# A change to a kernel

A Trainium2 kernel in raw Bass. Each change is traced through the code before it is run; then its result is given, and at the end why.

## The inputs

From the reference program:

~~~python
D_MODEL = 2048
BATCH = 1
SEQ = 256
DEPTH = 1
GRID_W = 64
CTX_LEN = 256
EPS = 1e-6
F32 = jnp.float32
SSD_D_INNER = 2048
SSD_HEADDIM = 64
SSD_HEADS = SSD_D_INNER // SSD_HEADDIM
SSD_GROUPS = 4
SSD_STATE = 128
SSD_CHUNK = 128
SSD_CONV = 5
SSD_GN = SSD_GROUPS * SSD_STATE
SSD_XBC = SSD_D_INNER + 2 * SSD_GN
HY_WIDTH = 2048
HY_ORDER = 2
HY_SHORT = 3
HY_EMB = 33
HY_BANDS = (HY_EMB - 1) // 2
HY_FILTER_HIDDEN = 64
HY_DECAY_TARGET = 1e-2
HY_FAST_DECAY_PCT = 0.3
HY_SLOW_DECAY_PCT = 1.5
N_BRANCH = 2
COL_Z = 0
COL_XBC = COL_Z + SSD_D_INNER
COL_DT = COL_XBC + SSD_XBC
COL_HY = COL_DT + 2 * SSD_HEADS
COL_GATE = COL_HY + (HY_ORDER + 1) * HY_WIDTH
IN_COLS = COL_GATE + N_BRANCH * D_MODEL
MOE_GROUPS = 4
MOE_PER_GROUP = 4
MOE_EXPERTS = MOE_GROUPS * MOE_PER_GROUP
MOE_HIDDEN = 512
MOE_TOPK = 2
kernel_name = 'hybrid_ssd_hyena_hmoe_dit_block'
~~~

The reference program's inputs, by name, type and shape:

~~~text
x: float32 [1, 256, 2048]
c: float32 [1, 2048]
ctx: float32 [1, 256, 2048]
c_ctx: float32 [2048]
ada_w: float32 [1, 2048, 12288]
ada_b: float32 [1, 12288]
norm1_g: float32 [1, 2048]
w_in: float32 [1, 2048, 15424]
ssd_conv_w: float32 [1, 5, 3072]
ssd_conv_b: float32 [1, 3072]
ssd_dt_bias: float32 [1, 2, 32]
ssd_a_log: float32 [1, 2, 32]
ssd_d: float32 [1, 32]
ssd_norm_g: float32 [1, 2048]
w_ssd_out: float32 [1, 2048, 2048]
hy_conv_w: float32 [1, 3, 6144]
hy_conv_b: float32 [1, 6144]
hy_f_w1: float32 [1, 33, 64]
hy_f_b1: float32 [1, 64]
hy_f_freq1: float32 [1, 64]
hy_f_w2: float32 [1, 64, 64]
hy_f_b2: float32 [1, 64]
hy_f_freq2: float32 [1, 64]
hy_f_w3: float32 [1, 64, 8192]
hy_bias: float32 [1, 2, 2048]
w_hy_out: float32 [1, 2048, 2048]
gate_b: float32 [1, 4096]
w_o: float32 [1, 2048, 2048]
norm2_g: float32 [1, 2048]
moe_w_rg: float32 [1, 2048, 4]
moe_b_rg: float32 [1, 4]
moe_w_re: float32 [1, 2048, 16]
moe_b_re: float32 [1, 16]
moe_w_gate: float32 [1, 16, 2048, 512]
moe_w_up: float32 [1, 16, 2048, 512]
moe_w_down: float32 [1, 16, 512, 2048]
final_g: float32 [2048]
~~~

## The kernel

This version passes the check below. Parts that the changes do not touch are left out, as marked.

~~~python
import math
from contextlib import ExitStack
import numpy as np
import concourse.bass as bass
from concourse import mybir
F32 = mybir.dt.float32
F32R = mybir.dt.float32r
ACT = mybir.ActivationFunctionType
ALU = mybir.AluOpType
AX_X = mybir.AxisListType.X
ds = bass.ds
P = 128
D = 2048
L = 256
KT = D // P
# ... lines 16 to 20 left out
GH = HEADS // GROUPS
# ... lines 22 to 29 left out
FILT, EMB = 64, 33
EXPERTS, PER, HID = 16, 4, 512
MG = EXPERTS // PER
SUB = 1024
RAW, HL = 8, 4
# ... lines 35 to 68 left out
    at = L / 2 - 0.5 - n
# ... lines 70 to 88 left out
    def at(self, back=0):
# ... lines 90 to 102 left out
class Stream:
    def __init__(self, k, sem):
        self.k, self.done = k, 0
        self.full = [sem(f"raw_full{s}") for s in range(RAW)]
        self.w_used, self.hi_ready, self.lo_ready = sem("w_used"), sem("hi_ready"), sem("lo_ready")
        self.base = 0
    def slot(self, j, a):
        return self.k.raw[:, j % RAW, :].rearrange("p (a n) -> p a n", a=a)
    def hi(self, j, a):
        return self.k.w_hi[:, j % HL, :].rearrange("p (a n) -> p a n", a=a)
    def lo(self, j, a):
        return self.k.w_lo[:, j % HL, :].rearrange("p (a n) -> p a n", a=a)
    def load(self, sp, j, src):
        sp.dma_start(self.slot(j, src.shape[1]), src).then_inc(self.full[j % RAW], 16)
    def wait_full(self, eng, i, per, j):
        eng.wait_ge(self.full[j % RAW], i * (16 * per // RAW) + 16 * (self.done // RAW + j // RAW + 1))
    def feed(self, sp, iters, per, src, used, following, start=0):
        base = self.base if used is self.lo_ready else 0
        def one(i, last):
            for j in range(per):
                if last and j + RAW >= per and following is None:
                    continue
                sp.wait_ge(used, i * per + (j + 1 + base))
                if j + RAW < per:
                    self.load(sp, j, src(i, j + RAW))
                elif last:
                    self.load(sp, j, following(j + RAW - per))
                else:
                    self.load(sp, j, src(i + 1, j + RAW - per))
        if iters > 1:
            with sp.Fori(start, iters - 1) as i:
                one(i, False)
        one(iters - 1, True)
    def split_hi(self, act, i, per, j):
        self.wait_full(act, i, per, j)
        act.wait_ge(self.w_used, i * per + (j + 1 + self.base))
        act.activation(self.k.w_hi[:, j % HL, :], self.k.raw[:, j % RAW, :], ACT.Copy).then_inc(self.hi_ready, 1)
    def split_lo(self, dve, i, per, j):
        dve.wait_ge(self.hi_ready, i * per + (j + 1 + self.base))
        dve.tensor_tensor(self.k.w_lo[:, j % HL, :], self.k.raw[:, j % RAW, :],
                          self.k.w_hi[:, j % HL, :].bitcast(F32), ALU.subtract).then_inc(self.lo_ready, 1)
def mm3(pe, out, lhs, rhs, start, stop):
    pe.matmul(out, lhs[0], rhs[0], start=start, stop=False)
    pe.matmul(out, lhs[0], rhs[1], start=False, stop=False)
    return pe.matmul(out, lhs[1], rhs[0], start=False, stop=stop)
def build(nc, io, consts):
    ctx = ExitStack()
    with ctx:
        k = Box()
        addr = [(nc.sbuf_base + 63) // 64 * 64]
        end = nc.sbuf_usable_end
        def place(name, shape, dt=F32, at=None):
# ... lines 155 to 157 left out
            assert where + size <= end, (name, where + size - end)
# ... lines 159 to 171 left out
        k.psum = [ctx.enter_context(nc.psum_tensor(f"bank{b}", [P, 512], F32)) for b in range(8)]
        k.raw = place("raw", [P, RAW, SUB])
        k.w_hi = place("w_hi", [P, HL, SUB], F32R)
        k.w_lo = place("w_lo", [P, HL, SUB], F32R)
        h_both = place("h", [P, 2, 2, KT, L], F32R)
        k.h_hi, k.h_lo = h_both[:, 0], h_both[:, 1]
        for part, name in enumerate(("h_hi", "h_lo")):
# ... lines 179 to 183 left out
        k.modc = place("modc", [P, 2, KT, 2])
        k.cpad = place("cpad", [P, KT, 32])
        k.small = place("small", [P, 64])
        k.hmid = place("hmid", [P, L])
        free = addr[0]
        st = Stream(k, sem)
# ... lines 190 to 192 left out
        ada_w = wview(io["ada_w"][0])
        w_in = wview(io["w_in"][0])
        def ada_src(i, j):
            return ada_w[:, j // 2:j // 2 + 1, ds(i * D + (j % 2) * SUB, SUB)]
        def ada_strips(pe, bank, j, w):
            kt = j // 2
            for n in range(2):
                strip = 2 * (j % 2) + n
                mm = pe.matmul(bank[32 * strip:32 * strip + 32, :], k.cpad[:, kt, :], w[:, 0, n * 512:(n + 1) * 512],
# ... lines 202 to 209 left out
        def xbc_src(i, j):
            return col_src(w_in, COL_XBC, 512, i, j)
        def z_src(i, j):
            return row_src(w_in, 0, GC, i, j)
        toks = place("p1_toks", [P, 4, D], at=free)
        mrow = place("p1_mrow", [P, 2, 512], at=after("p1_toks"))
        rows = place("p1_rows", [P, VEC_SLOTS, P], at=after("p1_mrow"))
        junk = place("p1_junk", [P, D], at=k.where["h_hi"][0])
        feats = place("p1_feats", [EMB, 2 * L], at=after("p1_rows"))
        fw1 = place("p1_fw1", [EMB, FILT], at=after("p1_feats"))
        fw2 = place("p1_fw2", [P, FILT], at=after("p1_fw1"))
        fvec = place("p1_fvec", [P, 4], at=after("p1_fw2"))
        farg = place("p1_farg", [P, 2, L], at=after("p1_fvec"))
        full = place("p1_full", [P, 4, 512], at=k.where["p1_toks"][0])
        xt = place("p1_xt", [P, 2, KT, L], at=k.where["h_lo"][0])
# ... lines 225 to 228 left out
        wdt_s = place("p1_wdt_s", [P, KT, P], F32R, at=after("wdt"))
        assert after("p1_farg") <= k.where["wdt"][0]
        strip_sum = k.small[:, 16:18]
        s = Box()
        (s.in_rows, s.in_c, s.in_tok, s.in_small, s.colT, s.cols, s.cact, s.raw_used, s.mrow, s.mT, s.mod, s.act, s.h1mm, s.h1arg, s.hm, s.tokT, s.xt, s.fulls, s.hi, s.lo, s.norm,
# ... lines 234 to 247 stand in the diff
            @block.sync
            def _(sp):
                sp.dma_start(k.tri[:], consts["tri"]).then_inc(s.in_c, 16)
                for name, n in VEC_ROWS:
# ... lines 252 to 256 left out
                    while r < n:
                        g = VEC_AT[name] + r
                        m = min(n - r, P - g % P)
                        sp.dma_start(rows[g % P:g % P + m, g // P, :], src[r:r + m, :]
                                     ).then_inc(s.in_c if name in ("c", "c_ctx") else s.in_rows, 16)
                        r += m
# ... lines 263 to 275 stand in the diff
                pool.dma_start(toks[:, 0:TT, :], io["x"][0].rearrange("(t p) d -> p t d", p=P)).then_inc(s.in_tok, 16)
                pool.dma_start(toks[:, TT:2 * TT, :],
                               io["ctx"][0].rearrange("(t p) d -> p t d", p=P)).then_inc(s.in_tok, 16)
                pool.dma_start(feats[:], consts["feats"]).then_inc(s.in_small, 16)
                pool.dma_start(fw1[:], io["hy_f_w1"][0]).then_inc(s.in_small, 16)
                for half in range(2):
                    rows_ = slice(half * FILT, (half + 1) * FILT)
                    pool.dma_start(fw2[rows_, :], io["hy_f_w2"][0]).then_inc(s.in_small, 16)
                    for n, name in enumerate(["hy_f_b1", "hy_f_freq1", "hy_f_b2", "hy_f_freq2"]):
                        pool.dma_start(fvec[rows_, n:n + 1],
                                       io[name].rearrange("a m -> m a")).then_inc(s.in_small, 16)
                pool.dma_start(wdt[:], w_in[:, :, COL_DT:COL_HY]).then_inc(s.wdt, 16)
            @block.tensor
            def _(pe):
                pe.sem_inc(st.w_used, HL)
# ... lines 291 to 317 stand in the diff
                        pe.wait_ge(s.xt, kt - 3)
                    for t in range(4):
# ... lines 320 to 342 stand in the diff
                    pe.transpose(k.psum[5][:, g * P:g * P + m], rows[0:m, g, :],
                                 k.tri[0:m, 0, 0:m]).then_inc(s.colT, 1)
                pe.wait_ge(s.in_small, 16 * 12)
                for half in range(2):
# ... lines 347 to 386 stand in the diff
                        act.wait_ge(own.sem, own.at())
                    own.inc(act.activation(junk[:], toks[:, t, :], ACT.Square,
# ... lines 389 to 413 stand in the diff
            def _(dve):
                own = k.own
                dve.memset(k.cpad[:], 0.0).then_inc(s.cols, 1)
                dve.wait_ge(s.in_c, 48)
                dve.tensor_reduce(strip_sum, k.ident.rearrange("p (n m) -> p m n", m=32)[:, 0:2, :], AX_X,
                                  ALU.add).then_inc(s.cols, 1)
# ... lines 420 to 431 stand in the diff
                    own.own(dve, dve.tensor_scalar(farg[:, 1, :], farg[:, 0, :], 1.0 / (2 * math.pi), None, ALU.mult))
                    own.own(dve, dve.tensor_scalar(farg[:, 1, :], farg[:, 1, :], ROT, None, ALU.add))
                    own.own(dve, dve.tensor_scalar(farg[:, 1, :], farg[:, 1, :], -ROT, None, ALU.add))
                    own.own(dve, dve.scalar_tensor_tensor(out=farg[:, 0, :], in0=farg[:, 1, :], scalar=-6.28125,
                                                          in1=farg[:, 0, :], op0=ALU.mult, op1=ALU.add))
                    own.own(dve, dve.scalar_tensor_tensor(out=farg[:, 0, :], in0=farg[:, 1, :],
                                                          scalar=-(2 * math.pi - 6.28125),
# ... lines 439 to 445 stand in the diff
                dve.wait_ge(s.norm, 2)
                own.own(dve, dve.reciprocal(k.small[:, 12:16], k.small[:, 8:12]))
                for t in range(4):
                    ins = dve.tensor_scalar(toks[:, t, :], toks[:, t, :], k.small[:, 12 + t:13 + t], None, ALU.mult)
                    own.own(dve, ins)
                dve.sem_inc(s.norm, 2)
                dve.wait_ge(s.colT, 1 + VEC_SLOTS)
                dve.wait_ge(s.cact, 1)
                dve.tensor_copy(k.vcol[:, 0:VEC_N], k.psum[5][:, 0:VEC_N]).then_inc(s.cols, 1)
# ... lines 455 to 478 stand in the diff
                    if kt >= 4:
                        dve.wait_ge(s.lo, kt - 3)
                    for v in range(2):
                        dve.tensor_scalar(full[:, kt % 4, v * L:(v + 1) * L], xt[:, v, kt, :],
                                          k.modc[:, 1, kt, v:v + 1], k.modc[:, 0, kt, v:v + 1],
                                          ALU.mult, ALU.add).then_inc(s.fulls, 1)
                def lows(kt):
                    dve.wait_ge(s.fulls, 2 * kt + 2)
                    dve.wait_ge(s.hi, kt + 1)
# ... lines 488 to 505 stand in the diff
        acc = place("p2_acc", [P, 2, CH_XC], at=after("p2_pad"))
        dtr = place("p3_dt", [P, 4, 64], at=after("wdt") + 6 * 4 * GC)
        adr = place("p3_ad", [P, 4, 64], at=after("p3_dt"))
# ... lines 509 to 520 left out
        with nc.Block() as block:
            @block.sync
            def _(sp):
                sp.dma_start(bc[:, 0:2, :], io["ssd_dt_bias"].rearrange("a b h -> a (b h)")[0]
                             .partition_broadcast(P).rearrange("p (b h) -> p b h", b=2)).then_inc(s.bc, 16)
                sp.dma_start(bc[:, 2:4, :], io["ssd_a_log"].rearrange("a b h -> a (b h)")[0]
                             .partition_broadcast(P).rearrange("p (b h) -> p b h", b=2)).then_inc(s.bc, 16)
                sp.dma_start(bc[:, 4, :], io["ssd_d"][0].partition_broadcast(P)).then_inc(s.bc, 16)
                st.feed(sp, 6, 8, xbc_src, st.lo_ready, lambda j: ada_src(2, j), start=1)
# ... lines 530 to 534 left out
            def _(pe):
# ... lines 536 to 543 left out
                def decay_sums():
# ... lines 545 to 547 left out
                    def total(n, d, *terms):
                        for m, (table, t) in enumerate(terms):
# ... lines 550 to 563 left out
                    for d, (first, second) in enumerate(((3, 2), (2, 3))):
                        pe.matmul(whole[:, d, :], k.ones, a[:, first, d, :], start=True, stop=False)
                        mm = pe.matmul(whole[:, d, :], k.ones, a[:, second, d, :], start=False, stop=True)
                    mm.then_inc(s.sums, 1)
                def project(i, p, both, between):
                    pe.wait_ge(s.padded, i * 4 + 2 * p + 2)
                    n = 512 if both else L
                    for q in range(4):
                        j = 4 * p + q
                        pe.wait_ge(st.lo_ready, i * 8 + j + 1 + st.base)
                        for c in range(2):
                            for kk in range(4):
                                kt = 4 * q + kk
                                w = (st.hi(j, 4)[:, kk, c * P:(c + 1) * P], st.lo(j, 4)[:, kk, c * P:(c + 1) * P])
                                h = ((k.h_hi[:, :, kt, :], k.h_lo[:, :, kt, :]) if both else
                                     (k.h_hi[:, 0, kt, :], k.h_lo[:, 0, kt, :]))
                                mm = mm3(pe, k.psum[2 * p + c][:, 0:n], w, h, kt == 0, kt == KT - 1)
                        mm.then_inc(st.w_used, 1)
                        if q in between:
                            between[q]()
# ... lines 584 to 597 left out
                def body(i, first=False, last=False):
                    project(i, 0, not last, {0: step_tokens, 2: first_turn, 3: decay_sums} if first else {})
                    if not first:
                        turn(i - 1, 1)
                    project(i, 1, not last, {1: second_turn} if first else {})
                    if not last:
                        turn(i, 0)
                body(1, first=True)
# ... lines 606 to 609 left out
            def _(act):
# ... lines 611 to 613 left out
                def copy_out(i, p, both):
                    act.wait_ge(st.w_used, i * 8 + 4 * p + 4 + HL + st.base)
# ... lines 616 to 635 left out
                def softplus():
# ... lines 637 to 641 left out
                    act.activation(u4[:, 1, :], u4[:, 1, :], ACT.Exp, scale=-1.0).then_inc(s.act, 1)
# ... lines 643 to 662 left out
                act.wait_ge(st.w_used, 8 + HL)
# ... lines 664 to 682 left out
            def _(dve):
# ... lines 684 to 706 left out
                def tokens(i, p):
                    for c in range(2):
                        dve.wait_ge(s.turned, i * 4 + 2 * p + c + 5)
                        dve.tensor_copy(k.xb[:, :, ds(i * 512 + (2 * p + c) * P, P)],
                                        k.psum[4 + 2 * p + c][:].rearrange("p (t n) -> p t n", t=4)
                                        ).then_inc(s.tok_copied, 1)
# ... lines 713 to 810 left out
        with nc.Block() as block:
# ... lines 812 to 832 left out
            def _(pe):
                with pe.Fori(0, GROUPS) as g:
                    def ada(part):
                        if part == 0:
                            pe.wait_ge(s.ada_row, g + 1)
                        for j in range(4 * part, 4 * part + 4):
                            st.wait_full(pe, g, 32, j)
                            ada_strips(pe, k.psum[0], j, st.slot(j, 1)).then_inc(s.ada_used, 1)
# ... lines 841 to 893 left out
            def _(act):
                act.sem_inc(s.ada_row, 1)
                with act.Fori(0, GROUPS) as g:
                    act.wait_ge(s.ydone, g + 1)
                    act.activation(bgt[:], k.xbc_act[:, ds(g, 1), 0:L].rearrange("p a n -> p (a n)"), ACT.Copy)
                    act.activation(cgt[:], k.ct[:, ds(g, 1), :].rearrange("p a n -> p (a n)"),
                                   ACT.Copy).then_inc(s.staged, 1)
                    def spans_b(z):
                        if z >= 2:
                            act.wait_ge(s.between, g * 4 + z - 1)
                        for h in range(4):
                            col = 4 * (z % 2) + h + HEADS
                            ins = act.activation(spans[z % 2][:, 1, h, :], k.above, ACT.Copy,
                                                 scale=adr[:, z // 2, ds(g * GH + col, 1)])
# ... lines 908 to 924 left out
                    act.activation(arow[:], k.psum[0][:], ACT.Copy).then_inc(s.ada_row, 1)
# ... lines 926 to 1018 left out
        (z.gate, z.yz, z.sq, z.ms, z.root, z.scaled, z.turned, z.full, z.hi, z.lo, z.sig, z.kept, z.kept0) = sems(
# ... lines 1020 to 1064 left out
        (s.zeroed, s.tables, s.w3, s.decay, s.padded, s.summed, s.conved, s.folded, s.turned,
         s.tcopied, s.hgen, s.hmul, s.nabs, s.nadd, s.nsum, s.bfly, s.kmm, s.kcopy, s.umm, s.prod, s.vmm,
         s.z2, s.full, s.hi, s.merged, s.pool) = sems(
# ... lines 1068 to 1075 left out
        with nc.Block() as block:
# ... lines 1077 to 1080 left out
            def _(pool):
                pool.wait_ge(z.lo, GROUPS)
                pool.memset(pad[:], 0.0).then_inc(s.zeroed, 1)
                def load_filter(n):
# ... lines 1085 to 1087 left out
                    cols = slice((n // 2) * 512, (n // 2) * 512 + 512)
                    for b in range(2):
                        pool.dma_start(w3[b * FILT:(b + 1) * FILT, :], w3_d[:, o, b, cols]).then_inc(s.w3, 16)
                    pool.dma_start(brow[:], io["hy_bias"][0, o:o + 1, cols]).then_inc(s.w3, 16)
# ... lines 1092 to 1129 left out
            def _(pe):
                def z_round(i):
                    if i >= 2:
                        pe.wait_ge(z.gate, i - 1)
                    for j in range(8):
                        n = 8 * i + j
                        pe.wait_ge(st.lo_ready, n + 1 + st.base)
# ... lines 1137 to 1142 left out
                        mm.then_inc(st.w_used, 1)
                def z_turn(i):
                    pe.wait_ge(z.scaled, i + 1)
                    if i:
                        pe.wait_ge(z.full, i)
# ... lines 1148 to 1152 left out
                def quarter(n, q, banks, a):
                    pe.wait_ge(st.lo_ready, n + 1 + st.base)
                    for c in range(2):
                        for kk in range(4):
                            kt = 4 * q + kk
                            cols = slice(c * P, (c + 1) * P)
# ... lines 1159 to 1161 left out
                    mm.then_inc(st.w_used, 1)
                def out_slab(n):
# ... lines 1164 to 1170 left out
                    if b < 2:
                        pe.wait_ge(z.lo, q + 1)
# ... lines 1173 to 1186 left out
                def project(b):
                    if b >= 2:
                        pe.wait_ge(s.summed, min(b - 1, 24))
                    if b > 25:
                        pe.wait_ge(s.padded, b - 1)
                    for q in range(4):
                        j = HY0 + 4 * b + q
                        pe.wait_ge(st.lo_ready, j + 1 + st.base)
                        for c in range(2):
                            bank = k.psum[2 * (b % 2) + c]
                            for kk in range(4 if b < 24 else 0):
                                kt = 4 * q + kk
                                cols = slice(c * P, (c + 1) * P)
                                mm = pe.matmul(bank[:], st.hi(j, 4)[:, kk, cols], h_both[:, :, 0, kt, :],
                                               start=(kt == 0), stop=False)
                                mm = pe.matmul(bank[:, 0:L], st.lo(j, 4)[:, kk, cols], k.h_hi[:, 0, kt, :],
                                               start=False, stop=(kt == KT - 1))
                            for kk in range(0 if b < 24 else 4):
                                kt = 4 * q + kk
                                cols = slice(c * P, (c + 1) * P)
                                mm = mm3(pe, k.psum[2 * (b % 2) + c][:, 0:L],
                                         (st.hi(j, 4)[:, kk, cols], st.lo(j, 4)[:, kk, cols]),
                                         (k.h_hi[:, 0, kt, :], k.h_lo[:, 0, kt, :]), kt == 0, kt == KT - 1)
                        mm.then_inc(st.w_used, 1)
# ... lines 1211 to 1236 left out
                def turn(n):
                    pe.wait_ge(s.folded, n + 1)
                    if n % 2 == 0 and n:
                        pe.wait_ge(s.full, n // 2)
# ... lines 1241 to 1257 left out
                for i in range(5):
                    first, second = 2 * i - 2, 2 * i - 1
# ... lines 1260 to 1281 left out
            def _(act):
                def gate(i):
                    act.wait_ge(st.w_used, 8 * i + 8 + HL + st.base)
# ... lines 1285 to 1298 left out
                def z_highs(i):
                    act.wait_ge(z.full, i + 1)
                    act.activation(k.ys_hi[:, 4 * i:4 * i + 4, :], full4[:], ACT.Copy).then_inc(z.hi, 1)
                def first_gate():
                    act.wait_ge(st.w_used, GATE0 + 4 + HL + st.base)
                    for c in range(2):
                        bias = VEC_AT["gate_b"] + c
                        ins = act.activation(k.merged[:, c, :], k.psum[c][:, 0:L], ACT.Sigmoid,
                                             bias=k.vcol[:, bias:bias + 1])
                    ins.then_inc(z.sig, 1)
                def keep(b):
                    act.wait_ge(st.w_used, OUT0 + (8 if b == 1 else 4 * b + 4) + HL + st.base)
# ... lines 1311 to 1332 left out
                def copy_out(b):
                    act.wait_ge(st.w_used, HY0 + 4 * b + 4 + HL + st.base)
# ... lines 1335 to 1341 left out
                    else:
# ... lines 1343 to 1346 left out
                        for c in range(2):
                            bias = VEC_AT["gate_b"] + 2 * (g + 1) + c
                            ins = act.activation(v[:, 2 * (g % 2) + c, :], k.psum[2 * (b % 2) + c][:, 0:L], ACT.Sigmoid,
                                                 bias=k.vcol[:, bias:bias + 1])
# ... lines 1351 to 1354 left out
                def keep_spectrum(n):
                    for m in range(4):
                        act.wait_ge(s.kmm, 4 * n + m + 1)
                        act.activation(ktab[:, m, :], k.psum[6 + m % 2][:], ACT.Copy).then_inc(s.kcopy, 1)
# ... lines 1359 to 1365 left out
                def highs(i):
                    act.wait_ge(s.full, i + 1)
                    act.activation(k.ys_hi[:, 4 * i:4 * i + 4, :], x2[:], ACT.Copy).then_inc(s.hi, 1)
                for i in range(5):
                    first, second = 2 * i - 2, 2 * i - 1
# ... lines 1371 to 1394 left out
            def _(dve):
# ... lines 1396 to 1407 left out
                def z_lows(i):
                    dve.wait_ge(z.turned, i + 1)
                    if i:
                        dve.wait_ge(z.lo, i)
# ... lines 1412 to 1414 left out
                    ins.then_inc(z.full, 1)
                    dve.wait_ge(z.hi, i + 1)
                    dve.tensor_tensor(k.ys_lo[:, 4 * i:4 * i + 4, :], full4[:],
                                      k.ys_hi[:, 4 * i:4 * i + 4, :].bitcast(F32), ALU.subtract).then_inc(z.lo, 1)
                def first_out():
                    dve.wait_ge(z.sig, 1)
                    dve.wait_ge(st.w_used, OUT0 + 7 + HL + st.base)
# ... lines 1422 to 1443 left out
                def conv(b):
                    i, part, half = b // 6, b % 6 // 2, b % 2
# ... lines 1446 to 1455 left out
                    if i and part == 2:
                        dve.wait_ge(s.hi, i)
# ... lines 1458 to 1536 left out
                def lows(i):
                    dve.wait_ge(s.hi, i + 1)
                    own.own(dve, dve.tensor_tensor(k.ys_lo[:, 4 * i:4 * i + 4, :], x2[:],
                                                   k.ys_hi[:, 4 * i:4 * i + 4, :].bitcast(F32), ALU.subtract))
                for i in range(5):
                    first, second = 2 * i - 2, 2 * i - 1
                    for pp in range(lanes(i)):
                        b = 6 * i + pp
                        splits(b)
                        if i and pp == 5:
                            scaled(second, x2).then_inc(s.full, 1)
# ... lines 1548 to 1559 left out
                        if i and pp == 2:
                            scaled(first, x1).then_inc(s.z2, 1)
# ... lines 1562 to 1614 left out
        first = nc.alloc_sbuf_tensor_at("first", [P, MG], mybir.dt.int32, offset=after("halves8"))
# ... lines 1616 to 1632 left out
        (s.in_r, s.norm, s.h2, s.turned, s.xt, s.wrs, s.ones_mm, s.raw, s.diag, s.full, s.hi, s.lo,
         s.made, s.ract, s.first, s.picks, s.picked, s.gx, s.lt_hi, s.lt_lo, s.turnp) = sems(
# ... lines 1635 to 1678 left out
        def expert_src(n, base):
            kind, e, q = order[n - MOE0]
# ... lines 1681 to 1686 left out
        with nc.Block() as block:
            @block.sync
            def _(sp):
                for n in range(RAW, MOE0):
                    sp.wait_ge(st.lo_ready, n - RAW + 1 + st.base)
                    st.load(sp, n, hyo_src(n // 8, n % 8) if n < WO0 else wo_src((n - WO0) // 8, n % 8))
                sp.wait_ge(s.first, 1)
                base = [sp.value_load(first[0:1, 0:1], min_val=0, max_val=EXPERTS - PER)]
                for n in range(MOE0, MOE0 + 24 * EXPERTS):
                    if n == gate_slab(1, 0):
                        sp.wait_ge(s.first, 2)
                        base += [sp.value_load(first[0:1, q:q + 1], min_val=0, max_val=EXPERTS - PER)
                                 for q in range(1, MG)]
                    sp.wait_ge(st.lo_ready, n - RAW + 1 + st.base)
                    st.load(sp, n, expert_src(n, base))
                for t in range(TT):
                    sp.wait_ge(s.ready, t + 1)
                    sp.dma_start(io["out"][0, t * P:(t + 1) * P, :], k.x[:, t, :]).then_inc(s.stored, 16)
                sp.wait_ge(s.stored, 16 * TT)
            @block.gpsimd
            def _(pool):
# ... lines 1708 to 1720 left out
                pool.wait_ge(st.w_used, WO0 - 4 + HL + st.base)
                pool.dma_start(gt1[:], k.ada_rows[0:D].partition_broadcast(P)).then_inc(s.in_b, 16)
                pool.dma_start(k.x[:], io["x"][0].rearrange("(t p) d -> p t d", p=P)).then_inc(s.in_b, 16)
                pool.wait_ge(st.w_used, MOE0 + HL + st.base)
                pool.dma_start(gt2[:], k.ada_rows[3 * D:4 * D].partition_broadcast(P)).then_inc(s.in_g, 16)
# ... lines 1726 to 1728 left out
            def _(pe):
                for n in range(WO0):
# ... lines 1731 to 1735 left out
                    pe.wait_ge(st.lo_ready, n + 1 + st.base)
                    for c in range(2):
                        for kk in range(4):
# ... lines 1739 to 1741 left out
                            cols = slice(c * P, (c + 1) * P)
                            mm = mm3(pe, k.psum[2 * (j // 4) + c][:, 0:L],
                                     (st.hi(n, 4)[:, kk, cols], st.lo(n, 4)[:, kk, cols]), a, kt == 0, kt == KT - 1)
                    mm.then_inc(st.w_used, 1)
# ... lines 1746 to 1833 left out
                def project(e, slab, q, bank):
                    n = slab(e, q)
                    pe.wait_ge(st.lo_ready, n + 1 + st.base)
                    for kk in range(2):
                        kt = 2 * q + kk
                        w = (st.hi(n, 2)[:, kk, :], st.lo(n, 2)[:, kk, :])
                        if little(e):
                            mm = mm2(k.psum[bank][:], lt[:, kt, :], w, kt == 0, kt == KT - 1)
                            continue
                        for t in range(tiles_of(e)):
                            mm = mm3(pe, k.psum[bank + t][:], acts(e, kt, t), w, kt == 0, kt == KT - 1)
                    mm.then_inc(st.w_used, 1)
# ... lines 1846 to 1862 left out
                def down(e, j):
                    n, slab = j // 2, down_slab(e, j)
# ... lines 1865 to 1945 left out
            def _(act):
# ... lines 1947 to 1949 left out
                for n in range(WO0):
                    st.split_hi(act, 0, 0, n)
                    i, j = n // 8, n % 8
                    if j == 7:
# ... lines 1954 to 1956 left out
                        for c in range(2):
                            bias = VEC_AT["gate_b"] + KT + 2 * i + c
                            ins = act.activation(g7[:, c, :], k.psum[c][:, 0:L], ACT.Sigmoid,
                                                 bias=k.vcol[:, bias:bias + 1])
# ... lines 1961 to 1994 left out
                def picked_highs(kt):
# ... lines 1996 to 1998 left out
                    own_gx = act.activation(gx[:, kt % 2, :], k.psum[6 + kt % 2][:, 0:MID + SM], ACT.Identity,
                                            bias=cc[:, kt:kt + 1], scale=cc[:, KT + kt:KT + kt + 1])
# ... lines 2001 to 2031 left out
                def light_highs(q):
                    if q:
                        act.wait_ge(s.spread, 8 * q)
                    for n in range(4):
                        cols = slice(n * 512, (n + 1) * 512)
# ... lines 2037 to 2086 left out
            def _(dve):
# ... lines 2088 to 2124 left out
                def residual(i):
                    dve.wait_ge(st.w_used, WO0 + 8 * i + 8 + HL + st.base)
                    cols = slice(i * 512, (i + 1) * 512)
# ... lines 2128 to 2310 left out
                def add_up(e, n):
# ... lines 2312 to 2314 left out
                    cols = slice(n * 512, (n + 1) * 512)
# ... lines 2316 to 2320 left out
                    else:
                        for t in range(TT):
                            bank = k.psum[4 + 2 * (n % 2) + t]
# ... lines 2324 to 2328 left out
                def read_light(q):
                    for n in range(4):
                        cols = slice(n * 512, (n + 1) * 512)
# ... lines 2332 to 2334 left out
                def add_spread(q, n):
                    for t in range(TT):
# ... lines 2337 to 2340 left out
                        cols = k.macc[:, t, n * 512:(n + 1) * 512]
# ... lines 2342 to 2425 left out
def kernel(**inputs):
# ... lines 2427 to 2430 left out
    for name, value in inputs.items():
# ... lines 2432 to 2435 left out
        io[name] = nc.dram_tensor("in_" + name, a.shape, F32, kind="ExternalInput").ap()
# ... lines 2437 to 2439 left out
    io["out"] = nc.dram_tensor("out", (1, L, D), F32, kind="ExternalOutput").ap()
# ... lines 2441 to 2443 left out
~~~

## The check

Each version is built for the chip and then run in the instruction-level simulator with its race detector on. The run must end, and the outputs must be finite and agree with the reference within bounds. A version can fail by a data race, a semaphore race, a deadlock, NaN or inf, wrong values, a read of memory that it has not written, or a refusal by the build. The simulator fills memory that was never written with NaN and refuses most reads of bytes that still belong to an earlier tile.

## Change 1, to the kernel above

~~~diff
--- before.py
+++ after.py
@@ -234,14 +234,30 @@
          s.wdt, s.dt_hi, s.dt_lo) = sems(
             "p1", "in_rows", "in_c", "in_tok", "in_small", "colT", "cols", "cact", "raw_used", "mrow", "mT", "mod", "act",
             "h1mm", "h1arg", "hm", "tokT", "xt", "fulls", "hi", "lo", "norm", "wdt", "dt_hi", "dt_lo")
-        PER_GROUP, GROUPS1, AHEAD = 9, KT // 2, 3
+        AHEAD = 3
         k.steps_done = sem("p1_steps_done")
+        TILES1 = (4, 4, 4, 2, 2)
+        FIRST1 = (0, 4, 8, 12, 14)
+        LAST1 = len(TILES1) - 1
+        def slabs_of(g):
+            return 4 * TILES1[g]
+        MOD, PROJ = "mod", "proj"
+        order1 = [(MOD, 0, j) for j in range(slabs_of(0))]
+        for g in range(1, LAST1 + 1):
+            for m in range(2 * g - 2, 2 * g):
+                order1.append((PROJ, m, 0))
+            order1 += [(MOD, g, j) for j in range(slabs_of(g))]
+        place1 = {slab: n for n, slab in enumerate(order1)}
         def first_src(n):
-            g, r = n // PER_GROUP, n % PER_GROUP
-            if r == 0:
+            kind, g, j = order1[n]
+            if kind == PROJ:
                 return w_in[:, 2 * g:2 * g + 2, COL_XBC:COL_XBC + 512]
-            half, q = (r - 1) // 4, (r - 1) % 4
-            return ada_w[:, 4 * q:4 * q + 4, half * D + g * 256:half * D + (g + 1) * 256]
+            width, rows_ = TILES1[g] * P, SUB // (TILES1[g] * P)
+            half, q = j // (KT // rows_), j % (KT // rows_)
+            at = half * D + FIRST1[g] * P
+            return ada_w[:, rows_ * q:rows_ * (q + 1), at:at + width]
+        def mods_done(g, j):
+            return sum(slabs_of(a) for a in range(g)) + j + 1
         ROT = 1.5 * 2.0 ** 23
         st.done += 64
         with nc.Block() as block:
@@ -263,13 +279,13 @@
                     if name == "c_ctx":
                         for n in range(RAW):
                             st.load(sp, n, first_src(n))
-                for n in range(RAW, PER_GROUP * GROUPS1 + RAW):
-                    g, r = (n - RAW) // PER_GROUP, (n - RAW) % PER_GROUP
-                    if r == 0:
+                for n in range(RAW, len(order1) + RAW):
+                    kind, g, j = order1[n - RAW]
+                    if kind == PROJ:
                         sp.wait_ge(st.lo_ready, g + 1)
                     else:
-                        sp.wait_ge(s.raw_used, 8 * g + r)
-                    st.load(sp, n, first_src(n) if n < PER_GROUP * GROUPS1 else xbc_src(1, n - PER_GROUP * GROUPS1))
+                        sp.wait_ge(s.raw_used, mods_done(g, j))
+                    st.load(sp, n, first_src(n) if n < len(order1) else xbc_src(1, n - len(order1)))
             n_rows_dma = sum((VEC_AT[n] + m - 1) // P - VEC_AT[n] // P + 1 for n, m in VEC_ROWS[2:])
             @block.gpsimd
             def _(pool):
@@ -291,27 +307,30 @@
                 pe.wait_ge(s.in_c, 48)
                 pe.transpose(k.psum[4][:, 0:2 * KT], rows[0:2 * KT, 0, :], k.tri[0:2 * KT, 0, 0:2 * KT]).then_inc(s.colT, 1)
                 pe.wait_ge(s.cact, 1)
-                def ada(g):
-                    if g >= 2:
-                        pe.wait_ge(s.mrow, g - 1)
-                    bank = k.psum[4 + 2 * (g % 2)]
-                    for r in range(1, PER_GROUP):
-                        n = PER_GROUP * g + r
-                        half, q = (r - 1) // 4, (r - 1) % 4
+                def mods(g, first, end):
+                    for j in range(first, end):
+                        n = place1[MOD, g, j]
+                        width, rows_ = TILES1[g] * P, SUB // (TILES1[g] * P)
+                        half, q = j // (KT // rows_), j % (KT // rows_)
+                        if g and q == 0:
+                            pe.wait_ge(s.mrow, 2 * g - 1 + half)
                         pe.wait_ge(st.full[n % RAW], 16 * (n // RAW + 1))
-                        for m in range(4):
-                            mm = pe.matmul(bank[32 * m:32 * m + 32, half * 256:(half + 1) * 256], k.cpad[:, 4 * q + m, :],
-                                           st.slot(n, 4)[:, m, :], start=(q == 0), stop=(q == 3))
+                        for m in range(rows_):
+                            kt = rows_ * q + m
+                            mm = pe.matmul(k.psum[4 + 2 * half][32 * (kt % 4):32 * (kt % 4) + 32, 0:width], k.cpad[:, kt, :],
+                                           st.slot(n, rows_)[:, m, :], start=(kt < 4), stop=(kt >= KT - 4))
                         mm.then_inc(s.raw_used, 1)
                 def columns(g):
-                    pe.wait_ge(s.mrow, g + 1)
+                    pe.wait_ge(s.mrow, 2 * g + 2)
                     if g:
                         pe.wait_ge(s.mod, 2 * g - 1)
-                    if g in (0, 3):
+                    if g in (0, 2):
                         pe.wait_ge(s.h1arg, 2 if g else 1)
-                    for b in range(4):
-                        mm = pe.matmul(k.psum[7][:, g * 8 + 2 * b:g * 8 + 2 * b + 2], mrow[:, g % 2, b * P:(b + 1) * P],
-                                       strip_sum, start=True, stop=True)
+                    for half in range(2):
+                        for b in range(TILES1[g]):
+                            at = 4 * FIRST1[g] + 2 * (half * TILES1[g] + b)
+                            mm = pe.matmul(k.psum[7][:, at:at + 2], mrow[:, half, b * P:(b + 1) * P], strip_sum,
+                                           start=True, stop=True)
                     mm.then_inc(s.mT, 1)
                 def tokens(kt):
                     if kt >= 4:
@@ -320,23 +339,23 @@
                         tr = pe.transpose(k.psum[kt % 4][:, t * P:(t + 1) * P],
                                           toks[:, t, kt * P:(kt + 1) * P], k.ident)
                     tr.then_inc(s.tokT, 1)
-                def project(g):
-                    pe.wait_ge(st.lo_ready, g + 1)
-                    pe.wait_ge(s.lo, 2 * g + 2)
-                    for kk in range(2):
-                        kt = 2 * g + kk
-                        h = k.h_hi[:, :, kt, :], k.h_lo[:, :, kt, :]
-                        for c in range(4):
-                            cols = slice(c * P, (c + 1) * P)
-                            mm = mm3(pe, k.psum[c][:], (st.hi(g, 2)[:, kk, cols], st.lo(g, 2)[:, kk, cols]), h,
-                                     kt == 0, kt == KT - 1)
-                    mm.then_inc(st.w_used, 1)
-                    for kt in (2 * g, 2 * g + 1):
-                        pe.matmul(k.psum[5][:], wdt_s[:, kt, :], k.h_hi[:, :, kt, :], start=(kt == 0), stop=False)
-                        mm = pe.matmul(k.psum[5][:], wdt_s[:, kt, :], k.h_lo[:, :, kt, :], start=False, stop=(kt == KT - 1))
-                    if g == GROUPS1 - 1:
+                def project(kt):
+                    m, kk = kt // 2, kt % 2
+                    if kk == 0:
+                        pe.wait_ge(st.lo_ready, m + 1)
+                    pe.wait_ge(s.lo, kt + 1)
+                    h = k.h_hi[:, :, kt, :], k.h_lo[:, :, kt, :]
+                    for c in range(4):
+                        cols = slice(c * P, (c + 1) * P)
+                        mm = mm3(pe, k.psum[c][:], (st.hi(m, 2)[:, kk, cols], st.lo(m, 2)[:, kk, cols]), h,
+                                 kt == 0, kt == KT - 1)
+                    if kk == 1:
+                        mm.then_inc(st.w_used, 1)
+                    pe.matmul(k.psum[5][:], wdt_s[:, kt, :], k.h_hi[:, :, kt, :], start=(kt == 0), stop=False)
+                    mm = pe.matmul(k.psum[5][:], wdt_s[:, kt, :], k.h_lo[:, :, kt, :], start=False, stop=(kt == KT - 1))
+                    if kt == KT - 1:
                         mm.then_inc(k.steps_done, 1)
-                ada(0)
+                mods(0, 0, 12)
                 pe.wait_ge(s.in_rows, 16 * n_rows_dma)
                 for g in range(VEC_SLOTS):
                     m = min(P, VEC_N - g * P)
@@ -347,40 +366,73 @@
                     mm = pe.matmul(k.psum[7][half * FILT:(half + 1) * FILT, 256:512], fw1[:],
                                    feats[:, half * L:(half + 1) * L], start=True, stop=True)
                 mm.then_inc(s.h1mm, 1)
-                ada(1)
+                mods(0, 12, 16)
+                mods(1, 0, 1)
                 pe.wait_ge(s.norm, 4)
-                for kt in range(KT):
-                    tokens(kt)
+                for j in range(8):
+                    tokens(2 * j)
+                    tokens(2 * j + 1)
+                    mods(1, j + 1, j + 2)
                 columns(0)
+                mods(1, 9, 13)
                 pe.wait_ge(s.xt, KT)
                 pe.wait_ge(s.cols, 4)
                 pe.wait_ge(s.dt_lo, 1)
-                for g in range(2, GROUPS1):
-                    ada(g)
-                    columns(g - 1)
-                    project(g - 2)
-                    if g == 3:
-                        pe.wait_ge(s.hm, 1)
-                        pe.wait_ge(s.mod, 5)
-                        for half in range(2):
-                            rows_ = slice(half * FILT, (half + 1) * FILT)
-                            mm = pe.matmul(k.psum[7][rows_, 256:512], fw2[rows_, :], k.hmid[rows_, :], start=True, stop=True)
-                        mm.then_inc(s.h1mm, 1)
-                columns(GROUPS1 - 1)
-                project(GROUPS1 - 2)
-                project(GROUPS1 - 1)
+                project(0)
+                mods(1, 13, 16)
+                project(1)
+                mods(2, 0, 1)
+                columns(1)
+                project(2)
+                mods(2, 1, 3)
+                project(3)
+                for kt in range(4, 8):
+                    mods(2, 3 * kt - 9, 3 * kt - 6)
+                    project(kt)
+                pe.wait_ge(s.hm, 1)
+                pe.wait_ge(s.mod, 3)
+                for half in range(2):
+                    rows_ = slice(half * FILT, (half + 1) * FILT)
+                    mm = pe.matmul(k.psum[7][rows_, 256:512], fw2[rows_, :], k.hmid[rows_, :], start=True, stop=True)
+                mm.then_inc(s.h1mm, 1)
+                mods(2, 15, 16)
+                mods(3, 0, 3)
+                columns(2)
+                mods(3, 3, 5)
+                project(8)
+                mods(3, 5, 7)
+                project(9)
+                mods(3, 7, 8)
+                project(10)
+                mods(4, 0, 2)
+                columns(3)
+                project(11)
+                mods(4, 2, 6)
+                project(12)
+                mods(4, 6, 8)
+                project(13)
+                columns(4)
+                project(14)
+                project(15)
             @block.scalar
             def _(act):
                 own = Steps(s.act)
                 def slab_high(m):
-                    act.wait_ge(st.full[m], 16 * (m + 1))
+                    n = place1[PROJ, m, 0]
+                    act.wait_ge(st.full[n % RAW], 16 * (n // RAW + 1))
                     act.wait_ge(st.w_used, m + 1)
-                    act.activation(k.w_hi[:, m % HL, :], k.raw[:, m, :], ACT.Copy).then_inc(st.hi_ready, 1)
+                    act.activation(k.w_hi[:, m % HL, :], k.raw[:, n % RAW, :], ACT.Copy).then_inc(st.hi_ready, 1)
+                def highs(g):
+                    act.wait_ge(s.mod, 2 * g + 2)
+                    for kt in range(FIRST1[g], FIRST1[g] + TILES1[g]):
+                        for v in range(2):
+                            ins = act.activation(k.h_hi[:, v, kt, :], xt[:, v, kt, :], ACT.Identity,
+                                                 bias=k.modc[:, 0, kt, v:v + 1], scale=k.modc[:, 1, kt, v:v + 1])
+                        ins.then_inc(s.hi, 1)
                 act.wait_ge(s.cols, 3)
                 act.activation(k.cpad[:, :, 0:2].rearrange("p kt v -> p v kt"),
                                k.vcol[:, VEC_AT["c"]:VEC_AT["c"] + 2 * KT].rearrange("p (v kt) -> p v kt", v=2),
                                ACT.Silu).then_inc(s.cact, 1)
-                slab_high(0)
                 act.wait_ge(s.in_tok, 32)
                 for t in range(4):
                     if t:
@@ -389,25 +441,21 @@
                                            accum_out=k.small[:, t:t + 1]))
                 act.wait_ge(s.norm, 1)
                 act.activation(k.small[:, 8:12], k.small[:, 4:8], ACT.Sqrt).then_inc(s.norm, 1)
-                slab_high(1)
                 act.wait_ge(s.wdt, 16)
                 act.activation(wdt_s[:, :, 0:64], wdt[:], ACT.Copy).then_inc(s.dt_hi, 1)
                 for kt in range(KT):
                     act.wait_ge(s.tokT, kt + 1)
                     act.activation(xt[:, :, kt, :], k.psum[kt % 4][:].rearrange("p (v n) -> p v n", v=2),
                                    ACT.Copy).then_inc(s.xt, 1)
-                for g in range(GROUPS1):
-                    if g and g + 1 < GROUPS1:
-                        slab_high(g + 1)
-                    if g in (0, 4):
-                        act.wait_ge(s.h1arg, 1 if g == 0 else 2)
+                act.wait_ge(s.xt, KT)
+                for g in range(LAST1 + 1):
+                    if g < LAST1:
+                        slab_high(2 * g)
+                        slab_high(2 * g + 1)
+                    if g in (0, 3):
+                        act.wait_ge(s.h1arg, 2 if g else 1)
                         act.activation(k.hmid[:], farg[:, 0, :], ACT.Sin).then_inc(s.hm, 1)
-                    act.wait_ge(s.mod, 2 * g + 2)
-                    for kt in (2 * g, 2 * g + 1):
-                        for v in range(2):
-                            ins = act.activation(k.h_hi[:, v, kt, :], xt[:, v, kt, :], ACT.Identity,
-                                                 bias=k.modc[:, 0, kt, v:v + 1], scale=k.modc[:, 1, kt, v:v + 1])
-                        ins.then_inc(s.hi, 1)
+                    highs(g)
                 for j in range(AHEAD):
                     st.split_hi(act, 1, 8, j)
             @block.vector
@@ -420,12 +468,15 @@
                 dve.wait_ge(s.colT, 1)
                 dve.tensor_copy(k.vcol[:, 0:2 * KT], k.psum[4][:, 0:2 * KT]).then_inc(s.cols, 1)
                 def slab_low(m):
+                    n = place1[PROJ, m, 0]
                     dve.wait_ge(st.hi_ready, m + 1)
-                    dve.tensor_tensor(k.w_lo[:, m % HL, :], k.raw[:, m, :], k.w_hi[:, m % HL, :].bitcast(F32),
+                    dve.tensor_tensor(k.w_lo[:, m % HL, :], k.raw[:, n % RAW, :], k.w_hi[:, m % HL, :].bitcast(F32),
                                       ALU.subtract).then_inc(st.lo_ready, 1)
                 def mod_rows(g):
-                    dve.wait_ge(s.raw_used, 8 * g + 8)
-                    dve.tensor_copy(mrow[:, g % 2, :], k.psum[4 + 2 * (g % 2)][:]).then_inc(s.mrow, 1)
+                    width = TILES1[g] * P
+                    for half in range(2):
+                        dve.wait_ge(s.raw_used, mods_done(g, (half + 1) * slabs_of(g) // 2 - 1))
+                        dve.tensor_copy(mrow[:, half, 0:width], k.psum[4 + 2 * half][:, 0:width]).then_inc(s.mrow, 1)
                 def sine_argument(bank, b, freq):
                     own.own(dve, dve.tensor_scalar(farg[:, 0, :], bank, fvec[:, b:b + 1],
                                                    fvec[:, freq:freq + 1], ALU.add, ALU.mult))
@@ -439,7 +490,6 @@
                                                           in1=farg[:, 0, :], op0=ALU.mult, op1=ALU.add))
                     own.own(dve, dve.tensor_scalar(farg[:, 0, :], farg[:, 0, :], math.pi, -math.pi, ALU.min, ALU.max))
                     dve.sem_inc(s.h1arg, 1)
-                slab_low(0)
                 dve.wait_ge(s.act, 4)
                 dve.tensor_scalar(k.small[:, 4:8], k.small[:, 0:4], 1.0 / D, EPS, ALU.mult,
                                   ALU.add).then_inc(s.norm, 1)
@@ -455,24 +505,23 @@
                 dve.wait_ge(s.dt_hi, 1)
                 dve.tensor_tensor(wdt_s[:, :, 64:P], wdt[:], wdt_s[:, :, 0:64].bitcast(F32),
                                   ALU.subtract).then_inc(s.dt_lo, 1)
-                mod_rows(0)
-                slab_low(1)
                 dve.wait_ge(s.h1mm, 1)
                 sine_argument(k.psum[7][:, 256:512], 0, 1)
-                mod_rows(1)
+                mod_rows(0)
                 bias = k.vcol[:, VEC_AT["ada_b"]:VEC_AT["ada_b"] + 2 * KT].rearrange("p (h kt) -> p h kt", h=2)
                 gain = k.vcol[:, VEC_AT["norm1_g"]:VEC_AT["norm1_g"] + KT]
                 def mod_columns(g):
                     dve.wait_ge(s.mT, g + 1)
                     if g == 0:
                         dve.wait_ge(s.cols, 4)
-                    two = slice(2 * g, 2 * g + 2)
-                    m = k.psum[7][:, g * 8:(g + 1) * 8].rearrange("p (h b v) -> p h b v", h=2, b=2)
-                    dve.tensor_tensor(k.modc[:, :, two, :], m, bias[:, :, two].unsqueeze(3).to_broadcast([P, 2, 2, 2]),
+                    n = TILES1[g]
+                    at = slice(FIRST1[g], FIRST1[g] + n)
+                    m = k.psum[7][:, 4 * FIRST1[g]:4 * FIRST1[g] + 4 * n].rearrange("p (h b v) -> p h b v", h=2, b=n)
+                    dve.tensor_tensor(k.modc[:, :, at, :], m, bias[:, :, at].unsqueeze(3).to_broadcast([P, 2, n, 2]),
                                       ALU.add).then_inc(s.mod, 1)
                     dve.wait_ge(s.mod, 2 * g + 1)
-                    dve.scalar_tensor_tensor(out=k.modc[:, 1, two, :], in0=k.modc[:, 1, two, :], scalar=1.0,
-                                             in1=gain[:, two].unsqueeze(2).to_broadcast([P, 2, 2]), op0=ALU.add,
+                    dve.scalar_tensor_tensor(out=k.modc[:, 1, at, :], in0=k.modc[:, 1, at, :], scalar=1.0,
+                                             in1=gain[:, at].unsqueeze(2).to_broadcast([P, n, 2]), op0=ALU.add,
                                              op1=ALU.mult).then_inc(s.mod, 1)
                     dve.wait_ge(s.mod, 2 * g + 2)
                 def modulated(kt):
@@ -488,18 +537,21 @@
                     dve.tensor_tensor(k.h_lo[:, :, kt, :], full[:, kt % 4, :].rearrange("p (v n) -> p v n", v=2),
                                       k.h_hi[:, :, kt, :].bitcast(F32), ALU.subtract).then_inc(s.lo, 1)
                 dve.wait_ge(s.xt, KT)
-                for g in range(GROUPS1):
-                    if g == 3:
+                for g in range(LAST1 + 1):
+                    if g == 2:
                         dve.wait_ge(s.h1mm, 2)
                         sine_argument(k.psum[7][:, 256:512], 2, 3)
-                    if g and g + 1 < GROUPS1:
-                        slab_low(g + 1)
+                    if g < LAST1:
+                        slab_low(2 * g)
+                        slab_low(2 * g + 1)
+                    mod_columns(g)
+                    modulated(FIRST1[g])
+                    for kt in range(FIRST1[g], FIRST1[g] + TILES1[g]):
+                        if kt + 1 < FIRST1[g] + TILES1[g]:
+                            modulated(kt + 1)
+                        lows(kt)
+                    if g < LAST1:
                         mod_rows(g + 1)
-                    mod_columns(g)
-                    for kt in (2 * g, 2 * g + 1):
-                        modulated(kt)
-                    for kt in (2 * g, 2 * g + 1):
-                        lows(kt)
                 for j in range(AHEAD):
                     st.split_lo(dve, 1, 8, j)
         pad = place("p2_pad", [P, 2, XPAD + CPAD], at=after("wdt"))
~~~

### Trace

1. The diff, hunk by hunk.
 - Setup: groups of (4,4,4,2,2) tiles, `order1`, `place1`, `first_src`, `mods_done`.
 - sync: slot refills wait on `st.lo_ready` for PROJ slabs and on `s.raw_used` for MOD slabs.
 - tensor: `mods` uses banks 4 and 6 by half; `columns` writes bank 7; `project` is per tile; a new schedule.
 - scalar: `slab_high` reads slot `n % RAW`; `highs(g)`; a new wait on `s.xt`.
 - vector: `slab_low`, `mod_rows` per half, `mod_columns` with n tiles, a new loop order.

2. Slab counts. `slabs_of` gives 16,16,16,8,8, which is 64 MOD, plus 8 PROJ: 72 in all. The old count was 9*8 = 72, and `st.done += 64` is unchanged. Loads run to n = 79, so 72 to 79 are `xbc_src(1, 0..7)` in slots 0 to 7. `place1` is MOD0 0–15, PROJ0 16, PROJ1 17, MOD1 18–33, PROJ2 34, PROJ3 35, MOD2 36–51, PROJ4 52, PROJ5 53, MOD3 54–61, PROJ6 62, PROJ7 63, MOD4 64–71.

3. Shapes. For 4 tiles, width is 512 and rows_ is 2, so 8 slabs per half. For 2 tiles, width is 256 and rows_ is 4, so 4 per half. Each slab is 1024 elements. `at` reaches 2048+14*128+256 = 4096, inside the mod columns. `st.load` reads a = `src.shape[1]`, and the matmul uses `st.slot(n, rows_)`, which agrees. PROJ is [P,2,512], a = 2.

4. Strip accumulation. kt 0..3 start strips 0..3, and kt 12..15 stop them. Each strip is one 32-partition quadrant at column tile 32*(kt%4), as `first_mm` clears by bank × quadrant in the Trainium skill's PSUM page. With rows_ = 2, slab 0 starts strips 0,1 and slab 1 starts 2,3. Halves live in banks 4 and 6. All four strips are written over 0:width, and `mod_rows` copies 0:width.

5. Does bank 4 still hold the colT transpose when `mods(0,...)` starts? PE waits `s.cact` 1; ACT waited `s.cols` 3, which follows the vcol copy. Closed. Bank 5 has the rows transposes; projection into bank 5 comes after `pe.wait_ge(s.cols, 4)`. Closed.

6. PE against DVE on banks 4 and 6. `s.mrow` rises by 2 per group. `mods(g)` at half 0 and q=0 waits 2g-1; at half 1 waits 2g. For g=1, half 0 waits 1, which is the half-0 copy of group 0, and half 1 waits 2. q==0 occurs once per half (j=0 and j=8 for KT//rows_=8). Closed for bank reuse.

7. `mrow` reuse. DVE `mod_rows(g+1)` overwrites `mrow[:, half]`, read by `columns(g)`. It is issued after `mod_columns(g)`, which waits `s.mT` g+1. `columns(g)` waits mrow 2g+2 and increments mT. Closed. Is `mod_rows(0)` free of early readers? Yes.

8. Sync waits. `mods_done(g,j)` for MOD0 j=0 is 1, correct. `raw_used` is incremented once per slab in order. PROJ m waits `lo_ready` m+1; the low follows the high, so both reads are over. Refill order is serial, so a PROJ refill stalls later loads: n=24 needs PROJ0's low, n=25 PROJ1's.

9. Is there a cycle there? PE executes `mods(0,0..15)`, `mods(1,0,1)`: n=18, whose load needs refill of slot 10, raw_used 11. Next, during tokens, `mods(1, 1..8)` uses n=19..26. n=24 sits in the slot of n=16, so its load waits `lo_ready >= 1`. n=24 is MOD1 j=6, used at `mods(1,6,7)`, in the loop with j=5, after tokens(10), tokens(11). `slab_high(0)` on ACT now comes after all sixteen xt copies and `act.wait_ge(s.xt, KT)`. Those need `s.tokT` up to 16, from tokens(12..15), issued at j=6 and 7, after `mods(1,6,7)`.

10. Check that chain by value. `place1[MOD,1,6]` = 18+6 = 24. PE waits `st.full[0] >= 16*(24//8+1)` = 64. Slot 0 loads are n=0,8,16,24, so the fourth is needed. Sync issues n=24 at iteration n=24 with `order1[16]` = (PROJ,0,0): `sp.wait_ge(st.lo_ready, 1)`. Is there an initial credit on `lo_ready`? `base` is 0 and `project(kt)` waits `lo_ready >= m+1` for slab m, so no credit; `pe.sem_inc(st.w_used, HL)` primes only `w_used`. The first increment of `lo_ready` is `slab_low(0)`.

11. Who runs `slab_low(0)`? The diff deletes the early `slab_low(0)` and `slab_low(1)` from DVE; it now sits in the final loop, after `dve.wait_ge(s.xt, KT)`. It needs `hi_ready` 1, from `slab_high(0)`, and the early `slab_high(0)` and `slab_high(1)` are removed from ACT. The one remaining is in the `for g` loop, after the kt loop with `act.wait_ge(s.tokT, kt + 1)` for kt up to 15.

12. Does PE pass tokens(12) before needing n=24? The loop is `for j in range(8): tokens(2j); tokens(2j+1); mods(1, j+1, j+2)`. j=0 takes MOD1 slab 1 (n=19), j=4 takes slab 5 (n=23), j=5 takes slab 6 (n=24). tokens issued by then: 0..11. So tokT reaches 12. ACT stops at kt=12 waiting tokT 13; `s.xt` stands at 12; DVE stops at `s.xt` 16 at the latest; `lo_ready` stays 0; sync stops; PE stops. A four-engine cycle.

13. Could the PE queue let tokens(12) pass the blocked matmul? The Trainium skill's tensor-engine page states MATMULs start and complete in program order, and only LDWEIGHTS is pulled ahead; a transpose is a matmul. Closed: no escape. Even the LDWEIGHTS cannot raise `s.tokT`.

14. Does anything stall earlier? `mods(0,12,16)` uses n=12..15, loaded on raw_used 5..8, met. n=18..23 need raw_used 11..16, met after MOD0. MOD1 half 0 waits mrow 1: DVE `mod_rows(0)` follows h1mm 1, which PE raises before `mods(0,12,16)`, and raw_used 8. DVE's earlier `s.norm` and `s.act` waits depend on the token loads and ACT squares; ACT's `s.cols` 3 is met before. The wdt wait needs only its DMA. PE's `s.norm` 4 is met by DVE. These pass.

15. Remaining places, briefly. `columns` covers bank 7 columns 0..63 (g=4: 4*14 + up to 6+2 = 64), clear of 256:512. `mod_columns` views [P,2,n,2] with matching order. The late `columns(g)` waits mod 2g-1, consistent with two increments per group. `mods(1,j+1)` up to j=7 is slab 8, n=26, waiting mrow 2. None precedes the stop of step 12.

16. Forecast: the certain fault on every schedule is the wait cycle among PE at `full[0] >= 64`, sync at `lo_ready >= 1`, DVE at `s.xt >= 16` and ACT at `s.tokT >= 13`. No race or wrong value was found ahead of it, so the run should never end.

Verdict before the run: it deadlocks (chance of passing: 3 in 100).

### Result

The version deadlocked.

~~~text
DeadlockException: Deadlock detected!
simulate(): machine quiescent with 44 timeline(s) still parked — deadlock:
  core 0 I-1051: parked on SemWait { wait: SyncWait { sync_type: semaphore, id: 129, ant_name: Some("p1_xt"), wait_mode: sem_ge_imm, wait_value: Some(16), wait_reg: None }, receive_overhead_ns: 11 }
  core 0 I-1237: parked on SemWait { wait: SyncWait { sync_type: semaphore, id: 96, ant_name: Some("barrier_Pool_Activation_PE_DVE_SP_gather"), wait_mode: sem_ge_imm, wait_value: Some(4), wait_reg: None }, receive_overhead_ns: 8 }
  core 0 I-132: parked on SemWait { wait: SyncWait { sync_type: semaphore, id: 112, ant_name: Some("lo_ready"), wait_mode: sem_ge_imm, wait_value: Some(1), wait_reg: None }, receive_overhead_ns: 0 }
  core 0 I-399: parked on SemWait { wait: SyncWait { sync_type: semaphore, id: 102, ant_name: Some("raw_full0"), wait_mode: sem_ge_imm, wait_value: Some(64), wait_reg: None }, receive_overhead_ns: 29 }
~~~

## Trying a fix

Steps 9 to 12 found it: `raw_full0` 64 is PE's wait for n=24, `lo_ready` 1 is sync's, `p1_xt` 16 is DVE's; ACT's `tokT` wait is not printed. Slabs 0 and 1 must be split before the `tokT` loop; this keeps the new schedule.

~~~diff
--- before.py
+++ after.py
@@ -444,4 +444,6 @@
                 act.wait_ge(s.wdt, 16)
                 act.activation(wdt_s[:, :, 0:64], wdt[:], ACT.Copy).then_inc(s.dt_hi, 1)
+                slab_high(0)
+                slab_high(1)
                 for kt in range(KT):
                     act.wait_ge(s.tokT, kt + 1)
@@ -450,5 +452,5 @@
                 act.wait_ge(s.xt, KT)
                 for g in range(LAST1 + 1):
-                    if g < LAST1:
+                    if 0 < g < LAST1:
                         slab_high(2 * g)
                         slab_high(2 * g + 1)
@@ -506,4 +508,6 @@
                 dve.tensor_tensor(wdt_s[:, :, 64:P], wdt[:], wdt_s[:, :, 0:64].bitcast(F32),
                                   ALU.subtract).then_inc(s.dt_lo, 1)
+                slab_low(0)
+                slab_low(1)
                 dve.wait_ge(s.h1mm, 1)
                 sine_argument(k.psum[7][:, 256:512], 0, 1)
@@ -542,5 +546,5 @@
                         dve.wait_ge(s.h1mm, 2)
                         sine_argument(k.psum[7][:, 256:512], 2, 3)
-                    if g < LAST1:
+                    if 0 < g < LAST1:
                         slab_low(2 * g)
                         slab_low(2 * g + 1)
~~~

Loads 16 and 17 need `raw_used` 9 and 10, which `mods(0, 0, 12)` gives without any token transpose. The early splits therefore raise `lo_ready` to 2 and release loads 24 and 25. Slabs 2 to 7 keep their places, each split once; their refills, `w_used` counts and `mrow` waits close in order through n=79. The remaining risk is a race or wrong value that the deadlock hid, in left-out lines or the regrouped strips. Chance of passing: 87 in 100.

The patched version passed the check.

The run confirms that early splits of slabs 0 and 1 break the cycle and that no second fault shows on the simulator; the patched version was not run on a chip. The patch cures the fault. It gives up the deferral of these splits: ACT's copies into `xt` now queue behind two of them. "must be split before the `tokT` loop" is too strict: ACT's two highs may stand inside it, before the wait at kt = 12, if DVE's two lows then stand between `mod_rows(0)` and `dve.wait_ge(s.xt, KT)`. With the highs behind any `tokT` wait, lows left where the patch puts them would hold back `mod_rows(0)`, whose `s.mrow` PE awaits in `mods(1, 0, 1)` before the first token transpose: a new cycle.

## Why change 1 failed

A wait cannot be met when its increment lies behind that wait; the rule comes from the code. Before the change, the splits of slabs 0 and 1 stood ahead of ACT's token copies and DVE's wait for all of them, so no refill that PE needed before the token transposes depended on them. The Trainium skill's hang page names unsatisfiable semaphore waits as a cause of hangs, so a chip would hang too (not run).

The trace in hindsight. The forecast was right, and steps 9 to 12 decided it. Step 9 has one false phrase: "n=18, whose load needs refill of slot 10". There are eight slots; n = 18 uses slot 18 % 8 = 2, last held by slab n = 10, and the threshold `raw_used` 11 is right. The result settles that no earlier wait stopped the run and that nothing pre-credits `lo_ready`. The helper behind `own.own` and lines 252 to 256 of the sync block are left out, so step 14's early progress rested partly on unseen lines; PE reaching its wait on `raw_full0` confirms it. ACT's wait for `tokT` 13 remains a deduction. The bank and `mrow` checks of steps 4 to 7 concern lines that the patched version keeps.

To carry over. When a change moves work that frees slots of an in-order load stream, find the loads behind that release, then the earliest consumer that needs any of them, and check that the moved work does not wait, directly or through other engines, for anything that the consumer's engine issues after that consumer.
